# A change to a kernel

A Trainium2 kernel in raw Bass. Each change is traced through the code before it is run; then its result is given, and at the end why.

## The inputs

From the reference program:

~~~python
D_MODEL = 1024
BATCH = 1
SEQ = 512
DEPTH = 2
N_MIXERS = 4
HEAD_DIM = 64
N_HEADS = D_MODEL // HEAD_DIM
SWA_KV_HEADS = 4
SWA_WINDOW = 128
SWA_BLOCK = 128
NSA_KV_GROUPS = 2
NSA_CMP_LEN = 32
NSA_CMP_STRIDE = 16
NSA_SEL_LEN = 64
NSA_TOPK = 8
NSA_WINDOW = 512
NSA_QBLOCK = 64
NSA_FORCE_BONUS = 1.0e4
GLA_HEADS = 4
GLA_DK = D_MODEL // 2
GLA_DV = D_MODEL
GLA_GATE_RANK = 16
GLA_TAU = 16.0
GLA_CHUNK = 64
POOL_WINDOWS = (2, 4, 8, 16)
POOL_GROUP = D_MODEL // 4
MEM_LEN = 256
XATTN_HEADS = 4
FFN_DIM = 2816
DN_ALPHA = (2 * DEPTH) ** 0.25
DN_BETA = (8 * DEPTH) ** -0.25
LN_EPS = 1e-5
NEG_INF = -1e30
SWA_IN = N_HEADS * HEAD_DIM + 2 * SWA_KV_HEADS * HEAD_DIM
NSA_IN = N_HEADS * HEAD_DIM + 6 * NSA_KV_GROUPS * HEAD_DIM + 3 * N_HEADS
GLA_IN = 2 * GLA_DK + 2 * GLA_DV + GLA_GATE_RANK
kernel_name = 'hybrid_interleaved_deepnorm_macaron_block'
~~~

The reference program's inputs, by name, type and shape:

~~~text
x: float32 [1, 512, 1024]
mem: float32 [1, 256, 1024]
ln_g: float32 [2, 4, 1024]
ln_b: float32 [2, 4, 1024]
ffn1_w_gate: float32 [2, 1024, 2816]
ffn1_w_up: float32 [2, 1024, 2816]
ffn1_w_down: float32 [2, 2816, 1024]
ffn2_w_gate: float32 [2, 1024, 2816]
ffn2_w_up: float32 [2, 1024, 2816]
ffn2_w_down: float32 [2, 2816, 1024]
xattn_w_q: float32 [2, 1024, 1024]
xattn_w_kv: float32 [2, 1024, 2048]
xattn_w_o: float32 [2, 1024, 1024]
swa_w_in: float32 [1, 1024, 1536]
swa_sinks: float32 [1, 16]
swa_w_out: float32 [1, 1024, 1024]
nsa_w_in: float32 [1, 1024, 1840]
nsa_cmp_pos: float32 [1, 2, 32, 64]
nsa_cmp_w1: float32 [1, 2, 32, 64, 64]
nsa_cmp_w2: float32 [1, 2, 64, 64]
nsa_w_out: float32 [1, 1024, 1024]
gla_w_in: float32 [0, 1024, 3088]
gla_w_gate2: float32 [0, 16, 512]
gla_b_gate: float32 [0, 512]
gla_norm_g: float32 [0, 256]
gla_w_out: float32 [0, 1024, 1024]
pool_w: float32 [0, 4, 256, 256]
pool_scale: float32 [0, 1024]
~~~

## The kernel

This version passes the check below. Parts that the changes do not touch are left out, as marked.

~~~python
from contextlib import ExitStack
import numpy as np
import concourse.bass as bass
from concourse import mybir
ALU = mybir.AluOpType
ACT = mybir.ActivationFunctionType
AX = mybir.AxisListType
F32 = mybir.dt.float32
F32R = mybir.dt.float32r
I32 = mybir.dt.int32
P = 128
D = 1024
KC = D // P
SEQ = 512
NT = SEQ // P
MEM = 256
DEPTH = 2
HEADS = 16
FFN = 2816
FPARTS = (8, 7, 7)
NPAIR = sum(FPARTS)
NCMP = SEQ // 16 - 1
EPS = 1e-5
ALPHA = (2 * DEPTH) ** 0.25
MASKED = -1.0e34
# ... lines 26 to 32 stand in the diff
X_PARTS = (0, 1, 2, 4, 6, 8)
LAST = (3, 4, 5, 6, 7)
FILL = {0: ((0, 0, 1), (0, 1, 1), (0, 2, 2), (0, 4, 2), (0, 6, 1)),
        1: ((0, 7, 1), (0, 8, 2), (0, 10, 2), (0, 12, 2), (0, 14, 2)),
        2: ((1, 0, 1), (1, 1, 1), (1, 2, 1)),
        3: ((1, 3, 1), (1, 4, 1)),
        4: ((1, 5, 1), (1, 6, 1)),
        5: ((1, 8, 2), (1, 10, 2), (1, 12, 2), (1, 14, 2), (1, 7, 1))}
FILL_BEHIND = {1: (1, 3), 3: (3,), 4: (3,), 5: (1, 4)}
X_BANK = {0: (6, 4), 1: (6, 4), 4: (6, 5), 5: (6, 4)}
FILL_BANK = (5, 7)
MEMORY = {0: 1, 1: 2, 3: 3, 4: 4, 5: 5}
TOKENS = {"swa": {0: 1, 1: 2, 2: 3}, "nsa": {1: 2, 3: 3}}
OUT_BANK = (7, 6, 5)
UP_BANK = (2, 3, 4, 5)
FIRST_BANK = (2, 3, 4)
S_BANK = (4, 5, 6)
T_BANK = {"swa": (2, 3), "nsa": (2, 3, 1), "x": (2, 3)}
O_BANK = {"swa": (0,), "nsa": (0,), "x": (0, 1)}
SEEN = {"swa": ((3, 2, 1, 0),), "nsa": ((3, 2), (1, 0))}
TURNS = 6
Q_BANK = {"swa": (1, 7), "nsa": (7, 7)}
NSA_TOKENS = 2 * P + 3 * HEADS
NSA_Q = (-10, -7, -6, -4, -3, -2, -1, 1)
WITHIN = {"swa": (-1, 0, 1, 2, 4, 6), "nsa": (-10, -7, -6, -3, 7, 10, 13)}
SWA_Q = (-4, -4, -3, -2, 0, 0, 1, 2)
B_MEAN, B_RSTD, B_SHIFT, B_VAR = 0, 1, 2, 3
def head_pairs(kind):
    if kind == "swa":
        return [(i, i + 4) if e == 0 else (8 + i, 12 + i) for i in range(4) for e in range(2)]
    return [(c, c + 8) for c in range(8)]
def slope(head):
    return float(2.0 ** (-8.0 * (head + 1) / HEADS))
class Stage:
    def __init__(self, kind, layer, ln):
        self.kind, self.layer, self.ln = kind, layer, ln
        self.up, self.out, self.fill = [], [], []
# ... lines 70 to 81 left out
class Group:
    def __init__(self, count, n, pair, part, first, gate, up, base):
        self.count, self.n, self.pair, self.part, self.first = count, n, pair, part, first
        self.gate, self.up, self.base = gate, up, base
        self.i = pair - max(first, WHOLE)
# ... lines 87 to 90 left out
class Mixer:
    def __init__(self, kind):
# ... lines 93 to 97 left out
        for p in range(8):
            self.base.append(len(self.units))
            first = len(self.values)
            for br in (("swa",) if kind == "swa" else ("sel", "cmp", "win")):
# ... lines 102 to 111 left out
                for j in (3, 2, 1, 0):
                    need = n0 + 7 - 2 * j
                    whole = len(self.queries(j)) <= 2
                    for parts in ([[(0, j), (1, j)]] if whole else [[(0, j)], [(1, j)]]):
                        late = parts[0][0] if j == 0 and not whole else 0
# ... lines 117 to 121 left out
            self.values[first:] = sorted(self.values[first:], key=lambda v: v[-1].at)
# ... lines 123 to 128 left out
        self.after = [v[-1].at + behind for v in self.values]
# ... lines 130 to 176 left out
def plan():
# ... lines 178 to 182 left out
    for ln in range(NLN):
        layer, which = divmod(ln, 4)
        kind = ("ffn", ("swa", "nsa")[layer % 2], "x", "ffn")[which]
        st = Stage(kind, layer, ln)
        st.fill0 = fills
        if kind == "ffn":
            st.s0, st.g0, st.p0, st.groups = len(sizes), count, NPAIR * len([s for s in stages if s.kind == "ffn"]), []
            for part, nf in enumerate(FPARTS):
                st.up.append([(slab(), slab()) for _ in range(nf)])
                st.out.append([slab(nf) for _ in range(KC)])
                h0 = sum(FPARTS[:part])
                mine = [Group(count + p - max(h0, WHOLE), count - st.g0 + p - max(h0, WHOLE), p, part, h0,
                              *st.up[part][p - h0], st.s0 % SLOTS) for p in range(max(h0, WHOLE), h0 + nf)]
# ... lines 196 to 211 left out
def build(nc, io):
# ... lines 213 to 215 left out
    with ExitStack() as ctx:
# ... lines 217 to 221 left out
        x_hi = sb("x_hi", [P, KC, SEQ], F32R)
        x_lo = sb("x_lo", [P, KC, SEQ], F32R)
# ... lines 224 to 248 left out
        gated = [f2[:, 512 * i:512 * (i + 1)] for i in range(2)]
        hidden = [f2[:, 1024 + 512 * i:1536 + 512 * i] for i in range(2)]
# ... lines 251 to 274 left out
        comb = {1: (x_hi[:, 0:4, half[1]], x_lo[:, 0:4, half[1]]), 2: (rows4[0], rows4[1]), 3: (rows4[2], rows4[3]),
# ... lines 276 to 300 left out
        bank = [ctx.enter_context(nc.psum_tensor(f"bank{i}", [P, 512], F32)) for i in range(8)]
# ... lines 302 to 305 left out
        slab_done = sem("slab_done")
# ... lines 307 to 353 left out
        diff_ready, comb_hi, comb_lo = sem("diff_ready"), sem("comb_hi"), sem("comb_lo")
        of_pairs = {k: sem(k) for k in ("gated", "hidden", "hhi", "hlo")}
        for st in stages:
            if st.kind == "ffn":
                names = ()
            elif st.kind == "x":
                names = ("qhi", "qlo", "s", "nm", "p", "rinv", "pn", "t", "hi", "lo", "pv", "ohi", "olo")
            else:
                names = ("sink",) * (st.kind == "swa") + ("khi", "klo", "vhi", "vlo", "qhi", "qlo", "s", "add", "p", "rinv", "pn", "t", "ta", "td",
                         "pv", "ohi", "olo", "chain")
                if st.kind == "nsa":
                    names += ("stk", "stk2", "c1", "bsb", "hsum", "gelu", "c2", "chi", "clo", "gexp", "gate",
                              "zero", "post", "gated")
# ... lines 367 to 375 left out
        for st in ffns:
            for g in sum(st.groups, []):
                grouped[g.gate], grouped[g.up] = g, g
            for part in st.out:
                for j, s in enumerate(part):
                    turned_slot[s] = (st.s0 + j) % SLOTS
        def slot(s):
            return turned_slot.get(s, s % SLOTS)
        def plain(s):
            return s + 1 - len([x for x in grouped if x <= s])
        def same_slot(s):
            return max((x for x in range(s) if x not in grouped and slot(x) == slot(s)), default=None)
        def wait_lo(engine, s):
# ... lines 389 to 391 left out
            else:
                engine.wait_ge(lo_ready, plain(s) - before)
# ... lines 394 to 410 left out
        def by_token(st, b, i=None):
# ... lines 412 to 446 left out
        def _(sp):
            rows = {7: 0, 8: 0}
            for s, n in enumerate(sizes):
                if s >= RAW and s - RAW in grouped:
                    g = grouped[s - RAW]
                    if s - RAW == g.gate:
# ... lines 453 to 470 left out
        def _(pool):
            at = [0]
            def feed(upto):
                while at[0] <= min(upto, total - 1):
# ... lines 475 to 478 left out
                    pool.wait_ge(hi_ready, plain(s))
# ... lines 480 to 508 left out
            def base(st, j):
                pool.tensor_tensor(t[:, j, :], x_hi[:, j, :].bitcast(F32), x_lo[:, j, :].bitcast(F32),
                                   ALU.add).then_inc(base_in, 1)
            def ffn(st):
                feed(st.up[0][WHOLE - 1][1])
# ... lines 514 to 520 left out
            def out_bases(st, scratch, count, load=None):
                first = st.out[0][0]
                feed(first + 2)
                pool.wait_ge(scratch, count)
                for j in range(KC):
                    base(st, j)
                    if j == 2 or j >= 4:
                        feed(first + max(j, 3))
# ... lines 529 to 534 left out
            def mixer(st):
                z, M = st.sem, mixers[st.kind]
                order = kv_order(st.kind)
                if st.kind == "nsa":
                    pool.wait_ge(slab_done, plain(st.slab[order[0]] - 1))
# ... lines 540 to 557 left out
                for n in range(M.n + 1):
# ... lines 559 to 567 left out
                    if u.br == "cmp":
                        pool.tensor_tensor(r8.rearrange("p (a b h) -> p a b h", a=2, b=2),
                                           q8.rearrange("p (a b h) -> p a b h", a=2, b=2),
                                           gates[:, :, 2 * u.p:2 * u.p + 2].rearrange("p (b a) h -> p a b h", a=2),
                                           ALU.mult).then_inc(z["gated"], 1)
                        pool.wait_ge(z["gated"], u.p + 1)
# ... lines 574 to 600 left out
            def norm(st):
                first = (st.fill[-1][2] if st.fill else st.out[-1])[-1] + 1
                for j in range(KC):
                    if j == 0:
                        feed(first + (2 if len(st.fill) < 3 else 1))
                    elif j == 1:
                        feed(first + 2)
                    elif j == 6:
                        feed(first + 3)
                    pool.wait_ge(x_full, kept(stages[st.ln + 1], j))
                    pool.tensor_tensor(x_lo[:, j, :], t[:, j, :], x_hi[:, j, :].bitcast(F32),
# ... lines 612 to 628 left out
        def _(act):
            at = [0]
            def feed(upto):
                while at[0] <= min(upto, total - 1):
# ... lines 633 to 637 left out
                    if same_slot(s) is not None:
                        act.wait_ge(slab_done, plain(same_slot(s)))
# ... lines 640 to 658 left out
            for k in range(KC):
                act.wait_ge(x_in[(0, 1, 2, 2, 3, 3, 4, 4)[k]], 16)
                act.activation(x_hi[:, k, :], t[:, k, :], ACT.Copy).then_inc(xhi_ready, 1)
                if k == 0:
                    feed(0)
            feed(1)
            act.dma_start(lng[:], io["ln_g"]).then_inc(consts_in, 16)
            act.dma_start(lnb[:], io["ln_b"]).then_inc(consts_in, 16)
            act.dma_start(sinks[:], io["sinks"]).then_inc(consts_in, 16)
            act.dma_start(cw2[:], io["cmp_w2"]).then_inc(consts_in, 16)
            def memory_in():
                act.dma_start(mem_raw, io["mem"]).then_inc(mem_in, 16)
            def memory_round(n):
                act.wait_ge(mem_in, 16 * n)
                act.activation(mem_hi, mem_raw, ACT.Copy).then_inc(mem_hi_ready, 1)
            def ffn(st):
                z = st.sem
                def gate(pair):
                    act.wait_ge(slab_done, plain(st.up[0][pair][0]))
                    if pair >= 2:
                        act.wait_ge(z["hidden"], st.p0 + pair - 1)
                    act.activation(gated[pair % 2], bank[UP_BANK[2 * pair % 4]][:], ACT.Silu).then_inc(z["gated"], 1)
                def hi(pair, first):
                    act.wait_ge(z["hidden"], st.p0 + pair + 1)
                    act.activation(h_hi[:, pair - first, :], hidden[pair % 2], ACT.Copy).then_inc(z["hhi"], 1)
                def comb_round(i, order):
                    act.wait_ge(diff_ready, 4 * ffns.index(st) + order + 1)
                    act.activation(comb[i][0], diff[i - 1], ACT.Copy).then_inc(comb_hi, 1)
                def gate_round(g):
                    landed(act, g.gate)
                    if g.i:
                        act.wait_ge(m2, g.count)
# ... lines 691 to 704 stand in the diff
                    landed(act, g.up)
                    if g.i >= 2:
                        act.wait_ge(m4, g.count - 1)
                    else:
                        act.wait_ge(slab_done, plain(st.out[g.part - 1][7] if g.part else st.s0 + 3))
                    act.activation(w_up(g)[0], raw_half(g.up, 1), ACT.Copy).then_inc(up_hi, 1)
                def keep1(g):
                    act.wait_ge(m1, g.count + 1)
                    act.activation(snaps(g, 0), bank_a(g)[:, 0:256], ACT.Copy).then_inc(snap1, 1)
                def keep2(g):
                    act.wait_ge(m6, g.count + 1)
                    act.activation(snaps(g, 1), bank_a(g)[:, 0:256], ACT.Copy).then_inc(snap2, 1)
                def keep3(g):
                    act.wait_ge(m5, g.count + 1)
                    act.activation(snaps(g, 2), bank_a(g)[:, 0:256], ACT.Copy).then_inc(snap3, 1)
                def silu_first(g):
                    act.wait_ge(first_out, g.count + 1)
                    own = gated[g.pair % 2][:, half[0]]
                    act.activation(own, own, ACT.Silu)
                def silu_second(g):
                    act.wait_ge(m3, g.count + 1)
                    act.wait_ge(z["hidden"], st.p0 + g.pair - 1)
# ... lines 727 to 747 stand in the diff
                    for g in mine:
                        if before and before is not begin:
                            keep3(before)
                        if g is not begin:
                            keep1(g)
                        if g.next:
                            gate_round(g.next)
                        if before:
                            silu_second(before)
                        if g.next:
                            pair_round(g.next, 0)
                        keep2(g)
                        if g.next:
                            if g is begin:
                                keep3(g)
                            pair_round(g.next, 1)
                        else:
                            feed(st.out[part][0])
                        if before:
                            hi(before.pair, before.first)
                        silu_first(g)
                        if g.next:
                            up_round(g.next)
                        before = g
                    feed(st.out[part][1])
                    keep3(before)
                    silu_second(before)
                    feed(st.out[part][2])
                    hi(before.pair, before.first)
                    after = st.groups[part + 1][0] if part + 1 < len(FPARTS) else None
                    if not after and st.ln in MEMORY:
# ... lines 779 to 781 left out
                    for j in range(KC):
# ... lines 783 to 785 left out
                        if after and j == 5:
                            gate_round(after)
                            pair_round(after, 0)
                        elif after and j == 6:
                            pair_round(after, 1)
# ... lines 791 to 807 left out
            def norm(st):
                n0 = KC * st.ln
                done = [0]
                def fill(upto):
                    while done[0] < min(upto, len(st.fill)):
                        lay, c, ss = st.fill[done[0]]
                        act.wait_ge(slab_done, plain(ss[-1]))
# ... lines 815 to 836 left out
                for j in range(KC):
# ... lines 838 to 841 left out
                    else:
                        act.activation(x_hi[:, j, :], st.x_at(t, bank, j), ACT.Identity, bias=b).then_inc(xhi_ready, 1)
# ... lines 844 to 883 left out
            def mixer(st):
                z, M = st.sem, mixers[st.kind]
                sl = st.slab
                if st.kind == "swa":
                    feed(sl["v1"])
                    for c in range(2):
                        act.wait_ge(slab_done, plain(sl[f"ks{c}"]))
                        for half in range(2):
                            keys_round(st, 2 * c + half, bank[FIRST_BANK[c]])
                    act.wait_ge(slab_done, plain(sl["q0"]))
                    q_round(st, M, 0, bank[FIRST_BANK[2]])
                    feed(sl["q2"])
                else:
                    feed(sl["q0"] - 1)
                    for n, name in enumerate(("kc", "vc")):
                        act.wait_ge(slab_done, plain(sl[name]))
# ... lines 900 to 903 left out
                    for n, name in enumerate(("ks", "kw")):
                        act.wait_ge(slab_done, plain(sl[name]))
# ... lines 906 to 910 left out
                    act.wait_ge(slab_done, plain(sl["q0"]))
# ... lines 912 to 933 left out
                for n in range(M.end):
# ... lines 935 to 941 left out
                    if st.kind == "swa" and n == max(TOKENS["swa"]):
                        act.wait_ge(slab_done, plain(sl["v1"]))
# ... lines 944 to 948 left out
                    for p in M.q_rounded(n):
                        act.wait_ge(slab_done, plain(sl[f"q{p}"]))
# ... lines 951 to 958 left out
            def values_nsa(st, k):
# ... lines 960 to 964 left out
                else:
                    act.wait_ge(slab_done, plain(st.slab["gl"]))
# ... lines 967 to 988 left out
            def cross(st):
                z, sl = st.sem, st.slab
                def q_copy(c):
# ... lines 992 to 994 left out
                    act.wait_ge(slab_done, plain(sl[f"q{c}"]))
                    act.activation(h_hi[:, 4 + 2 * (h % 2) + f, :], b[:], ACT.Copy, scale=1 / 16).then_inc(z["qhi"], 1)
                def turned(h, j):
# ... lines 998 to 1000 left out
                    act.activation(pt[:, j, :], bank[T_BANK["x"][j]][:], ACT.Copy).then_inc(z["hi"], 1)
# ... lines 1002 to 1039 left out
        def _(dve):
# ... lines 1041 to 1044 left out
            def remainder(s):
                dve.wait_ge(hi_ready, plain(s))
                dve.tensor_tensor(w_lo[:, slot(s), :], w_raw[:, s % RAW, :], w_hi[:, slot(s), :].bitcast(F32),
                                  ALU.subtract).then_inc(lo_dve, 1)
            for k in range(KC):
                dve.wait_ge(xhi_ready, k + 1)
                dve.tensor_tensor(x_lo[:, k, :], t[:, k, :], x_hi[:, k, :].bitcast(F32),
# ... lines 1052 to 1054 left out
            def out_chunk(st, part, j):
# ... lines 1056 to 1064 left out
                if not last:
                    dve.wait_ge(slab_done, plain(st.out[part][j]))
# ... lines 1067 to 1075 left out
                if j == 0:
                    dve.wait_ge(slab_done, plain(st.out[part][0]))
# ... lines 1078 to 1092 left out
                dve.wait_ge(slab_done, plain(st.out[part][j]))
# ... lines 1094 to 1114 left out
            def norm(st):
# ... lines 1116 to 1136 left out
                def lo(j):
                    dve.wait_ge(xhi_ready, KC * (st.ln + 1) + j + 1)
                    dve.wait_ge(scaled, n0 + j + 1)
                    dve.scalar_tensor_tensor(out=x_lo[:, j, :], in0=st.x_at(t, bank, j), scalar=lnb[:, st.ln, j:j + 1],
                                             in1=x_hi[:, j, :].bitcast(F32), op0=ALU.add,
                                             op1=ALU.subtract).then_inc(x_ready, 1)
# ... lines 1143 to 1163 left out
                for j in range(KC):
                    scale(j)
                    if j and st is not final and not st.keeps:
                        lo(j - 1)
# ... lines 1168 to 1172 left out
                if st is not final and not st.keeps:
                    lo(KC - 1)
                fill(len(st.fill))
            def ffn(st):
                z = st.sem
                def hid(pair, up, scalar):
                    if pair >= 2:
                        dve.wait_ge(z["hhi"], st.p0 + pair - 1)
                        dve.wait_ge(z["hlo"], st.p0 + pair - 1)
                    dve.wait_ge(z["gated"], st.p0 + pair + 1)
                    dve.scalar_tensor_tensor(out=hidden[pair % 2], in0=gated[pair % 2], scalar=scalar, in1=up, op0=ALU.mult,
                                             op1=ALU.mult).then_inc(z["hidden"], 1)
                def whole(pair):
                    dve.wait_ge(slab_done, plain(st.up[0][pair][1]))
                    hid(pair, bank[UP_BANK[(2 * pair + 1) % 4]][:], 0.5)
                def lo(pair, first):
                    dve.wait_ge(z["hhi"], st.p0 + pair + 1)
                    dve.tensor_tensor(h_lo[:, pair - first, :], hidden[pair % 2], h_hi[:, pair - first, :].bitcast(F32),
                                      ALU.subtract).then_inc(z["hlo"], 1)
                d0 = 4 * ffns.index(st)
                def differences(which):
                    k1, k2 = t[:, 0:4, :], t[:, 4:8, :]
                    if which == 1:
                        dve.tensor_tensor(diff[0], k1[:, :, half[0]], k1[:, :, half[1]], ALU.subtract).then_inc(diff_ready, 1)
                    elif which == 2:
                        dve.wait_ge(diff_ready, d0 + 1)
                        dve.scalar_tensor_tensor(out=diff[1], in0=diff[0], scalar=-1.0, in1=k2[:, :, half[1]], op0=ALU.mult,
                                                 op1=ALU.subtract).then_inc(diff_ready, 1)
                    elif which == 3:
                        dve.tensor_tensor(diff[2], k2[:, :, half[1]], k1[:, :, half[1]], ALU.subtract).then_inc(diff_ready, 1)
                    else:
                        dve.wait_ge(diff_ready, d0 + 2)
                        dve.scalar_tensor_tensor(out=diff[3], in0=diff[1], scalar=-1.0, in1=k2[:, :, half[0]], op0=ALU.mult,
                                                 op1=ALU.subtract).then_inc(diff_ready, 1)
                def comb_rest(i, order):
                    dve.wait_ge(comb_hi, d0 + order + 1)
                    dve.tensor_tensor(comb[i][1], diff[i - 1], comb[i][0].bitcast(F32), ALU.subtract).then_inc(comb_lo, 1)
                def sums_first(g):
                    landed(dve, g.up)
# ... lines 1212 to 1214 left out
                    dve.tensor_tensor(wsum[:, 1024:1536], raw_half(g.up, 0), raw_half(g.up, 1), ALU.add).then_inc(wsum_ready, 1)
                    landed(dve, g.gate)
                    dve.tensor_tensor(wsum[:, 512:1024], raw_half(g.gate, 0), raw_half(g.up, 0),
                                      ALU.add).then_inc(wsum_ready, 1)
                def sums_second(g):
                    dve.wait_ge(wsum_ready, 4 * g.count + 1)
                    dve.tensor_tensor(wsum[:, 0:512], wsum[:, 1024:1536], raw_half(g.gate, 0), ALU.add).then_inc(wsum_ready, 1)
                    dve.wait_ge(wsum_ready, 4 * g.count + 3)
                    dve.tensor_tensor(wsum[:, 1536:2048], wsum[:, 0:512], raw_half(g.gate, 1), ALU.add).then_inc(wsum_ready, 1)
                def gate_rest(g):
                    dve.wait_ge(gate_hi, g.count + 1)
                    hi, lo = w_gate(g)
                    dve.tensor_tensor(lo, raw(g.gate), hi.bitcast(F32), ALU.subtract).then_inc(gate_lo, 1)
                def pair_rest(g):
                    hi, rest = w_pair(g, 0)
                    dve.wait_ge(pair_hi, 2 * g.count + 1)
                    dve.tensor_tensor(rest, wsum[:, 0:1024], hi.bitcast(F32), ALU.subtract).then_inc(pair_lo, 1)
                def late_rest(g):
                    hi, rest = w_pair(g, 1)
                    dve.wait_ge(pair_hi, 2 * g.count + 2)
                    dve.tensor_tensor(rest, wsum[:, 1024:2048], hi.bitcast(F32), ALU.subtract).then_inc(late_lo, 1)
                def up_rest(g):
                    hi, rest = w_up(g)
                    dve.wait_ge(up_hi, g.count + 1)
                    dve.tensor_tensor(rest, raw_half(g.up, 1), hi.bitcast(F32), ALU.subtract).then_inc(up_lo, 1)
                def first(g):
                    dve.wait_ge(snap1, g.count + 1)
                    dve.wait_ge(m2, g.count + 1)
                    dve.tensor_tensor(gated[g.pair % 2][:, half[0]], snaps(g, 0), bank_b(g)[:, half[1]],
                                      ALU.add).then_inc(first_out, 1)
                def up2(g):
                    dve.wait_ge(snap3, g.count + 1)
                    dve.wait_ge(m7, g.count + 1)
                    dve.tensor_tensor(bank_b(g)[:, half[1]], snaps(g, 2), bank_b(g)[:, half[0]], ALU.add).then_inc(up2_out, 1)
                def up1(g):
                    dve.wait_ge(snap2, g.count + 1)
                    dve.wait_ge(m4, g.count + 1)
                    dve.tensor_tensor(bank_b(g)[:, half[0]], snaps(g, 1), bank_b(g)[:, half[0]], ALU.add).then_inc(up1_out, 1)
                    dve.wait_ge(up1_out, g.count + 1)
                    hid(g.pair, bank_b(g)[:], -0.5)
                begin = st.groups[0][0]
                if st.ln:
# ... lines 1257 to 1281 stand in the diff
                    for g in mine:
                        if before:
                            up2(before)
                        if g.i == 1:
                            first(g)
                        if g.next:
                            sums_first(g.next)
                        if g.i != 1 and g is not begin:
                            first(g)
                        if g.next:
                            sums_second(g.next)
                            if g is not begin:
                                gate_rest(g.next)
                            pair_rest(g.next)
                        if before:
                            up1(before)
                        if g.next:
                            late_rest(g.next)
                        if before:
                            lo(before.pair, before.first)
                        if g.next:
                            up_rest(g.next)
                        before = g
                    up2(before)
                    up1(before)
                    lo(before.pair, before.first)
                    after = st.groups[part + 1][0] if part + 1 < len(FPARTS) else None
                    for j in range(KC):
                        out_chunk(st, part, j)
                        if after and j == 4:
                            sums_first(after)
                            sums_second(after)
                        elif after and j == 5:
                            gate_rest(after)
# ... lines 1316 to 1318 left out
                    if after:
                        up_rest(after)
# ... lines 1321 to 1336 left out
            def mixer(st):
# ... lines 1338 to 1371 left out
                def gate(k):
                    g = gates[:, NT - 1 - k, :]
                    dve.wait_ge(z["gexp"], k + 1)
                    link(dve.tensor_scalar(g, g, 1.0, None, ALU.add))
                    dve.reciprocal(g, g).then_inc(z["gate"], 1)
                    dve.wait_ge(z["gate"], k + 1)
                if st.kind == "nsa":
                    gate(0)
                    gate(1)
# ... lines 1381 to 1395 left out
                def biased(u):
# ... lines 1397 to 1420 left out
                    if st.kind == "swa":
                        bias, first = dist[:, 896 - w:896], nsinks[:, 2 * u.p + u.half:2 * u.p + u.half + 1]
# ... lines 1423 to 1425 left out
                    else:
                        bias, first, dst = dist[:, 512 - w:512], 3.0e38, dst[:, 0:w]
                    dve.tensor_tensor_reduce(dst, src[:, 0:w], bias, -slope(h), first, ALU.add, ALU.min,
                                             negm[:, c:c + 1]).then_inc(z["add"], 1)
                for n in range(M.end):
                    if n < M.n:
                        biased(M.units[n])
                    if st.kind == "nsa" and n - 3 in TOKENS["nsa"]:
                        gate(TOKENS["nsa"][n - 3])
# ... lines 1435 to 1443 left out
                    if st.kind == "swa" and n == max(TOKENS["swa"]):
                        dve.wait_ge(slab_done, plain(st.slab["v1"]))
# ... lines 1446 to 1456 left out
            def cross(st):
# ... lines 1458 to 1467 left out
                for h in range(4):
# ... lines 1469 to 1478 left out
                    for j in range(2):
                        dve.wait_ge(z["hi"], 2 * h + j + 1)
                        dve.tensor_tensor(pt[:, 2 + j, :], bank[T_BANK["x"][j]][:], pt[:, j, :].bitcast(F32),
                                          ALU.subtract).then_inc(z["lo"], 1)
# ... lines 1483 to 1499 left out
        def _(pe):
            def chunk(s, dst, m_hi, m_lo, k, n, moving=SEQ):
# ... lines 1502 to 1507 left out
                if k == n - 1:
                    last.then_inc(slab_done, 1)
            def product(s, dst, m_hi, m_lo, n):
                for k in range(n):
                    chunk(s, dst, m_hi, m_lo, k, n)
            def together(st, group):
                group = [(s, dst, 2 * (n == 2)) for n, (s, dst) in enumerate(group)]
                for k in range(KC):
                    w = slice(k * P, (k + 1) * P)
                    pe.wait_ge(xhi_ready, KC * st.ln + k + 1)
                    for s, dst, behind in group:
                        if k == 0:
                            pe.wait_ge(hi_ready, plain(s))
                        pe.matmul(dst, w_hi[:, slot(s), w], x_hi[:, k, :], start=k == 0, stop=False)
                    if k == KC - 1:
                        break
                    for s, dst, behind in group:
# ... lines 1525 to 1527 left out
                        if m >= 0:
                            pe.matmul(dst, w_lo[:, slot(s), m * P:(m + 1) * P], x_hi[:, m, :], start=False, stop=False)
                    pe.wait_ge(x_ready, KC * st.ln + k + 1)
                    for s, dst, behind in group:
                        pe.matmul(dst, w_hi[:, slot(s), w], x_lo[:, k, :], start=False, stop=False)
                for s, dst, behind in group:
                    for m in range(KC - 1 - behind, KC):
                        pe.matmul(dst, w_lo[:, slot(s), m * P:(m + 1) * P], x_hi[:, m, :], start=False, stop=False)
                    pe.wait_ge(x_ready, KC * (st.ln + 1))
                    pe.matmul(dst, w_hi[:, slot(s), (KC - 1) * P:KC * P], x_lo[:, KC - 1, :], start=False,
                              stop=True).then_inc(slab_done, 1)
            def alone(st, s, dst):
                pe.wait_ge(hi_ready, plain(s))
                for k in range(KC):
                    pe.wait_ge(xhi_ready, KC * st.ln + k + 1)
                    pe.matmul(dst, w_hi[:, slot(s), k * P:(k + 1) * P], x_hi[:, k, :], start=k == 0, stop=False)
                wait_lo(pe, s)
                for k in range(KC):
                    pe.matmul(dst, w_lo[:, slot(s), k * P:(k + 1) * P], x_hi[:, k, :], start=False, stop=False)
                for k in range(KC):
                    pe.wait_ge(x_ready, KC * st.ln + k + 1)
                    last = pe.matmul(dst, w_hi[:, slot(s), k * P:(k + 1) * P], x_lo[:, k, :], start=False,
                                     stop=k == KC - 1)
                last.then_inc(slab_done, 1)
            def first_slab(s, dst):
                pe.wait_ge(pool_set, 5)
                warm(10)
                pe.wait_ge(hi_ready, plain(s))
                for k in range(KC + 2):
                    if k < KC:
                        pe.wait_ge(xhi_ready, k + 1)
                        pe.matmul(dst, w_hi[:, slot(s), k * P:(k + 1) * P], x_hi[:, k, :], start=k == 0, stop=False)
                    if 1 <= k <= KC:
                        pe.wait_ge(x_ready, k)
                        pe.matmul(dst, w_hi[:, slot(s), (k - 1) * P:k * P], x_lo[:, k - 1, :], start=False, stop=False)
                    if k == 2:
                        wait_lo(pe, s)
                    if k >= 2:
                        last = pe.matmul(dst, w_lo[:, slot(s), (k - 2) * P:(k - 1) * P], x_hi[:, k - 2, :], start=False,
                                         stop=k == KC + 1)
                last.then_inc(slab_done, 1)
            def by_pass(s, dst):
                pe.wait_ge(hi_ready, plain(s))
                for k in range(KC):
                    pe.matmul(dst, w_hi[:, slot(s), k * P:(k + 1) * P], x_hi[:, k, :], start=k == 0, stop=False)
                for k in range(KC):
                    pe.matmul(dst, w_hi[:, slot(s), k * P:(k + 1) * P], x_lo[:, k, :], start=False, stop=False)
                wait_lo(pe, s)
                for k in range(KC):
                    last = pe.matmul(dst, w_lo[:, slot(s), k * P:(k + 1) * P], x_hi[:, k, :], start=False,
                                     stop=k == KC - 1)
                last.then_inc(slab_done, 1)
            def token_major(ss, b, i, src_hi, src_lo, width):
# ... lines 1581 to 1583 left out
                for k in range(KC):
                    if width == NSA_TOKENS:
                        w = slice(k * width, (k + 1) * width)
                        hi, lo = [m[:, a:a + len(ss), :].rearrange("p s d -> p (s d)")[:, w] for m in (w_hi, w_lo)]
                        dst = b
                    else:
                        w = slice(k * P, (k + 1) * P)
                        hi, lo = w_hi[:, a:a + len(ss), w], w_lo[:, a:a + len(ss), w]
                        dst = b.rearrange("p (s d) -> p s d", d=P)
                    pe.matmul(dst, src_hi[:, k, rows], hi, start=k == 0, stop=False)
                    pe.matmul(dst, src_lo[:, k, rows], hi, start=False, stop=False)
                    last = pe.matmul(dst, src_hi[:, k, rows], lo, start=False, stop=k == KC - 1)
                return last
            def out_slab(st, part, j, chunks):
# ... lines 1598 to 1601 left out
                for k in chunks:
# ... lines 1603 to 1611 left out
                    if j == 0 or (st.kind != "ffn" and j < 3):
                        pe.wait_ge(z["hlo"] if st.kind == "ffn" else z["olo"], (st.p0 if st.kind == "ffn" else 0) + h0 + k + 1)
                    chunk(s, bank[OUT_BANK[j % 3]][:], h_hi, h_lo, k, n)
            def fill_slabs(st, m, chunks=range(KC)):
# ... lines 1616 to 1634 left out
                if KC - 1 in chunks:
                    last.then_inc(slab_done, 2)
# ... lines 1637 to 1677 left out
                pe.wait_ge(lead_ready, st.ln + 1)
                pe.matmul(bank[B_SHIFT][:], ones8[:], lead, start=True, stop=True).then_inc(shift_ready, 1)
            def out(st, part, begun):
                n = FPARTS[part] if st.kind == "ffn" else KC
                for j in range(KC):
                    out_slab(st, part, j, range(begun.get(j, 0), n))
                    if j == (1 if st.kind == "ffn" else 2) and part == len(st.out) - 1:
                        shift(st)
            def quarter(dst, w, i, moving, begin, rest, done):
                hi, lo = w
                m_hi, m_lo = moving
                columns = [slice(512 * i + P * k, 512 * i + P * k + P) for k in range(4)]
                for k, c in enumerate(columns):
                    pe.matmul(dst, hi[:, c], m_hi[:, k, :], start=begin and k == 0, stop=False, skip_group_check=True)
                for k, c in enumerate(columns):
                    pe.matmul(dst, hi[:, c], m_lo[:, k, :], start=False, stop=False, skip_group_check=True)
                pe.wait_ge(*rest)
                for k, c in enumerate(columns):
                    last = pe.matmul(dst, lo[:, c], m_hi[:, k, :], start=False, stop=k == 3, skip_group_check=True)
                last.then_inc(done, 1)
            def x_block(rows, cols):
                k = slice(4 * rows, 4 * rows + 4)
                return x_hi[:, k, half[cols]], x_lo[:, k, half[cols]]
            def ffn(st):
                z = st.sem
                c0 = 4 * ffns.index(st)
                def prod1(g):
                    if g.n == 1:
                        pe.wait_ge(z["hidden"], st.p0 + WHOLE)
                    else:
                        pe.wait_ge(z["gated"], st.p0 + max(g.pair - 1, WHOLE))
# ... lines 1709 to 1715 stand in the diff
                    pe.wait_ge(pair_hi, 2 * g.count + 2)
# ... lines 1717 to 1729 stand in the diff
                def prod6(g):
                    if g.n == 0:
                        pe.wait_ge(comb_lo, c0 + 1)
                    pe.wait_ge(snap1, g.count + 1)
                    pe.wait_ge(pair_hi, 2 * g.count + 1)
                    quarter(bank_a(g)[:, 0:256], w_pair(g, 0), 0, comb[2], False, (pair_lo, g.count + 1), m6)
                def prod7(g):
                    if g.n == 0:
                        pe.wait_ge(comb_lo, c0 + 2)
                    pe.wait_ge(first_out, g.count + 1)
                    quarter(bank_b(g)[:, half[0]], w_pair(g, 0), 1, comb[3], False, (pair_lo, g.count + 1), m7)
                group = [(st.up[0][0][0], bank[2][:]), (st.up[0][0][1], bank[3][:]), (st.up[0][1][0], bank[4][:])]
                if st.ln:
                    together(st, group)
                else:
                    first_slab(*group[0])
                    by_pass(*group[1])
# ... lines 1747 to 1756 stand in the diff
                        prod1(g)
                        prod2(g)
                        if before:
                            prod3(before)
                        prod6(g)
                        if before:
                            prod4(before)
                        prod7(g)
                        prod5(g)
                        before = g
                    out_slab(st, part, 0, range(0, 3))
                    prod3(before)
                    out_slab(st, part, 0, range(3, 5))
                    prod4(before)
                    out_slab(st, part, 0, range(5, nf - 1))
                    out_slab(st, part, 1, range(0, 3))
                    out(st, part, {0: nf - 1, 1: 3})
            def fill_banks(st):
                if st.ln:
                    before = stages[st.ln - 1]
                    if before.fill:
                        pe.wait_ge(fill_lo, before.fill0 + len(before.fill))
            def q_chunk(st, M, p, k):
                if k == 0:
                    if st.kind == "nsa":
                        pe.wait_ge(st.sem["qlo"], 2 * p)
                    elif p > 2:
                        pe.wait_ge(st.sem["qlo"], 2 * p - 2)
                    if p == 1 and st.kind == "nsa":
                        pe.wait_ge(st.sem["gexp"], 1)
                    elif p == 2 and st.kind == "swa":
                        pe.wait_ge(st.sem["vlo"], 1)
                chunk(st.slab[f"q{p}"], bank[M.q_bank(p)][:], x_hi, x_lo, k, KC)
# ... lines 1790 to 1837 left out
            def values(st, M, v):
# ... lines 1839 to 1850 left out
                begin, end = v == M.first_value(p), v == M.last_value(p)
                ring = len(O_BANK[st.kind])
                if begin and p >= ring:
                    pe.wait_ge(z["olo"], p - ring + 1)
                elif begin and p == 0 and st.kind == "swa":
                    pe.wait_ge(z["vhi"], 1)
                    pe.wait_ge(z["vlo"], 1)
                elif begin and p == 0:
# ... lines 1859 to 1868 left out
                for n, (half, j, probs) in enumerate(parts):
                    rows, i0 = slice(64 * half, 64 * half + 64), M.queries(j)[0]
                    o = dst[rows, P * i0:P * (i0 + len(M.queries(j)))]
                    last = pe.matmul(o, vals[:, b, j, rows], probs, start=begin and n < 2, stop=end and n >= len(parts) - 2,
                                     skip_group_check=True)
                last.then_inc(z["pv"], 1)
            def mixer(st):
                z, M, sl = st.sem, mixers[st.kind], st.slab
                if st.kind == "swa":
                    alone(st, sl["ks0"], bank[2][:])
                    product(sl["ks1"], bank[3][:], x_hi, x_lo, KC)
                    product(sl["q0"], bank[4][:], x_hi, x_lo, KC)
# ... lines 1881 to 1883 left out
                else:
                    together(st, [(sl["kc"], bank[2][:]), (sl["vc"], bank[3][:]), (sl["ks"], bank[4][:])])
                    fill_banks(st)
                    product(sl["kw"], bank[5][:], x_hi, x_lo, KC)
                    product(sl["q0"], bank[6][:], x_hi, x_lo, KC)
# ... lines 1889 to 1938 left out
            def tokens(st, k):
                sl = st.slab
                if st.kind == "swa":
                    last = token_major([sl["v0"], sl["v1"]], bank[k // 2][:, 256 * (k % 2):256 * (k % 2) + 256], k, x_hi, x_lo,
                                       256)
                    if k == NT - 1:
                        last.then_inc(slab_done, 2)
                    return
                last = token_major([sl["vs"], sl["vw"], sl["gl"]], bank[(7, 0, 1, 2)[k]][:, 0:NSA_TOKENS], NT - 1 - k, x_hi,
                                   x_lo, NSA_TOKENS)
                if k == NT - 1:
                    last.then_inc(slab_done, 3)
# ... lines 1951 to 1956 left out
            def cross(st):
                z, sl = st.sem, st.slab
                alone(st, sl["q0"], bank[2][:])
                product(sl["q1"], bank[3][:], x_hi, x_lo, KC)
                product(sl["q2"], bank[4][:], x_hi, x_lo, KC)
                fill_banks(st)
                def q(c):
                    if c >= 5:
                        pe.wait_ge(z["qlo"], c - 1)
                    product(sl[f"q{c}"], bank[(7, 6)[c % 2]][:], x_hi, x_lo, KC)
# ... lines 1967 to 1982 left out
                def turn_x(h, j):
                    pe.wait_ge(z["pn"], 4 * h + 4)
                    if h:
                        pe.wait_ge(z["lo"], 2 * h - 1 + j)
# ... lines 1987 to 1992 left out
                def values_x(h, f):
# ... lines 1994 to 1996 left out
                    for j in range(2):
                        pe.wait_ge(z["lo"], 2 * h + j + 1)
# ... lines 1999 to 2042 left out
def lay_out(a):
    w8, w7 = [], []
    mem_slabs = [slabs(w) for w in a["xattn_w_kv"]]
    def ffn(i, gate, up, down):
        g, u = slabs(a[gate][i]), slabs(a[up][i])
# ... lines 2048 to 2053 left out
    def mixer(kind):
        w_in, w_out = a[kind + "_w_in"][0], a[kind + "_w_out"][0]
        heads = [h for pair in head_pairs(kind) for h in pair]
# ... lines 2057 to 2087 left out
    swa_heads = [h for pair in head_pairs("swa") for h in pair]
# ... lines 2089 to 2092 left out
    after = np.concatenate([pos[:, :, 1:], np.zeros_like(pos[:, :, :1])], 2)
# ... lines 2094 to 2116 left out
~~~

## The check

Each version is built for the chip and then run in the instruction-level simulator with its race detector on. The run must end, and the outputs must be finite and agree with the reference within bounds. A version can fail by a data race, a semaphore race, a deadlock, NaN or inf, wrong values, a read of memory that it has not written, or a refusal by the build. The simulator fills memory that was never written with NaN and refuses most reads of bytes that still belong to an earlier tile.

## Change 1, to the kernel above

~~~diff
--- before.py
+++ after.py
@@ -26,7 +26,7 @@
 EMPTY = -1.0e29
 SLOTS = 4
 RAW = 3
-WHOLE = 3
+WHOLE = 2
 SLAB = KC * P
 NLN = 4 * DEPTH
 KEEPS = (2, 3, 6)
@@ -691,14 +691,14 @@
                     elif g.part:
                         act.wait_ge(slab_done, plain(st.out[g.part - 1][4]))
                     else:
-                        act.wait_ge(slab_done, plain(st.s0 + 4))
+                        act.wait_ge(slab_done, plain(st.s0))
                     act.activation(w_gate(g)[0], raw(g.gate), ACT.Copy).then_inc(gate_hi, 1)
                 def pair_round(g, second):
                     act.wait_ge(wsum_ready, 4 * g.count + 3 + second)
                     if g.i >= 2:
                         act.wait_ge((m7, m3)[second], g.count - 1)
                     elif g.i == 1:
-                        act.wait_ge(slab_done, plain(st.out[g.part - 1][6] if g.part else st.s0 + 5))
+                        act.wait_ge(slab_done, plain(st.out[g.part - 1][6] if g.part else st.s0 + 2))
                     act.activation(w_pair(g, second)[0], wsum[:, 1024 * second:1024 * second + 1024],
                                    ACT.Copy).then_inc(pair_hi, 1)
                 def up_round(g):
@@ -727,21 +727,19 @@
                     act.activation(gated[g.pair % 2][:, half[1]], bank_a(g)[:, 0:256], ACT.Silu).then_inc(z["gated"], 1)
                 begin = st.groups[0][0]
                 feed(st.up[0][WHOLE - 1][1])
+                comb_round(2, 1)
+                gate_round(begin)
                 gate(0)
-                comb_round(2, 1)
+                pair_round(begin, 0)
                 hi(0, 0)
                 gate(1)
                 comb_round(3, 2)
+                pair_round(begin, 1)
                 hi(1, 0)
+                keep1(begin)
+                act.wait_ge(slab_done, plain(st.s0 + 3))
+                comb_round(1, 0)
                 comb_round(4, 3)
-                pair_round(begin, 0)
-                gate_round(begin)
-                gate(2)
-                pair_round(begin, 1)
-                hi(2, 0)
-                keep1(begin)
-                act.wait_ge(slab_done, plain(st.s0 + 5))
-                comb_round(1, 0)
                 up_round(begin)
                 for part, mine in enumerate(st.groups):
                     before = None
@@ -1257,25 +1255,23 @@
                     dve.wait_ge(x_full, kept(st, KC - 1))
                 differences(1)
                 differences(2)
-                differences(3)
-                whole(0)
-                lo(0, 0)
-                comb_rest(2, 0)
-                differences(4)
-                whole(1)
-                lo(1, 0)
-                comb_rest(3, 1)
+                gate_rest(begin)
                 sums_first(begin)
                 sums_second(begin)
-                comb_rest(4, 2)
-                gate_rest(begin)
+                whole(0)
+                comb_rest(2, 0)
                 pair_rest(begin)
-                whole(2)
+                lo(0, 0)
+                differences(3)
+                whole(1)
+                first(begin)
+                comb_rest(3, 1)
                 late_rest(begin)
-                lo(2, 0)
-                first(begin)
-                comb_rest(1, 3)
+                lo(1, 0)
+                comb_rest(1, 2)
                 gate_rest(begin.next)
+                differences(4)
+                comb_rest(4, 3)
                 up_rest(begin)
                 for part, mine in enumerate(st.groups):
                     before = None
@@ -1709,7 +1705,7 @@
                     pe.wait_ge(gate_hi, g.count + 1)
                     quarter(bank_a(g)[:, 0:256], w_gate(g), 0, x_block(0, 0), True, (gate_lo, g.count + 1), m1)
                 def prod2(g):
-                    pe.wait_ge(z["hidden"], st.p0 + max(g.pair - 1, 2))
+                    pe.wait_ge(z["hidden"], st.p0 + max(g.pair - 1, WHOLE - 1))
                     quarter(bank_b(g)[:, half[1]], w_gate(g), 1, x_block(1, 0), True, (gate_lo, g.count + 1), m2)
                 def prod3(g):
                     pe.wait_ge(snap3, g.count + 1)
@@ -1717,13 +1713,13 @@
                     quarter(bank_a(g)[:, 0:256], w_pair(g, 1), 1, x_block(1, 1), False, (late_lo, g.count + 1), m3)
                 def prod4(g):
                     if g.n == 0:
-                        pe.wait_ge(comb_lo, c0 + 3)
+                        pe.wait_ge(comb_lo, c0 + 4)
                     pe.wait_ge(up_hi, g.count + 1)
                     pe.wait_ge(up2_out, g.count + 1)
                     quarter(bank_b(g)[:, half[0]], w_up(g), 0, comb[4], False, (up_lo, g.count + 1), m4)
                 def prod5(g):
                     if g.n == 0:
-                        pe.wait_ge(comb_lo, c0 + 4)
+                        pe.wait_ge(comb_lo, c0 + 3)
                     pe.wait_ge(snap2, g.count + 1)
                     pe.wait_ge(pair_hi, 2 * g.count + 2)
                     quarter(bank_a(g)[:, 0:256], w_pair(g, 1), 0, comb[1], False, (late_lo, g.count + 1), m5)
@@ -1747,10 +1743,6 @@
                     by_pass(*group[2])
                 fill_banks(st)
                 product(st.up[0][1][1], bank[5][:], x_hi, x_lo, KC)
-                pe.wait_ge(z["gated"], st.p0 + 1)
-                product(st.up[0][2][0], bank[2][:], x_hi, x_lo, KC)
-                pe.wait_ge(z["hidden"], st.p0 + 1)
-                product(st.up[0][2][1], bank[3][:], x_hi, x_lo, KC)
                 for part, nf in enumerate(FPARTS):
                     before = None
                     for g in st.groups[part]:
~~~

### Trace

1. The diff, hunk by hunk.
 - `WHOLE` goes from 3 to 2, so pair 2 becomes the first grouped pair and slabs s0+4 and s0+5 become its raw gate and up. `plain`, `grouped` and `g.i` follow.
 - `gate_round` for the first group waits on slab s0 instead of s0+4. `pair_round` for `g.i == 1` waits on s0+2 instead of s0+5.
 - The ScalarE prologue is reordered. `gate(2)` and `hi(2, 0)` go, and `comb_round` runs 2, 3, 1, 4.
 - The VectorE prologue is reordered. `whole(2)` and `lo(2, 0)` go, `differences(4)` moves near the end, and `comb_rest` runs 2, 3, 1, 4.
 - `prod2` uses `WHOLE - 1`. `prod4` and `prod5` swap their `comb_lo` counts.
 - TensorE loses the two products of pair 2 with their waits on `gated` and `hidden`.

2. Slab numbers for part 0: pair 0 is s0 and s0+1, pair 1 is s0+2 and s0+3, and pair 2 is now raw s0+4 and s0+5. With `max(first, WHOLE)` = 2, begin is pair 2 with n = 0 and i = 0. Its successor is pair 3 with n = 1 and i = 1. Take the first FFN, so begin.count = 0, next.count = 1 and d0 = 0.

3. Does `gate_round(begin)` overwrite weights still being read? It waits with `act.wait_ge(slab_done, plain(st.s0))`. Later parts wait on `st.out[g.part - 1][4]`, whose slot is base+0, so the gate target appears to be the slot of s0. No later whole slab now reuses that slot in part 0, since s0+4 is grouped. The definition of `w_gate` is left out; the printed waits agree with the new number.

4. For `pair_round` with i = 1, later parts wait on out slab 6, at base+2. The new s0+2 is the slab at base+2, and s0+1 finishes before it in `together`. `pair_round` with i = 0 carries no slab wait in any version, so its target cannot be judged from the printed lines. The `w_pair` definition is left out.

5. PSUM for begin. `prod1` with n = 0 waits for `gated` of max(1, 2) = 2, so both Silu reads have ended. `prod2` waits for `hidden` of max(1, 1) = 1, so `whole(0)` has read its up bank. `prod1` with n = 1 waits for `hidden` 2. `prod2` at pair 3 waits for max(2, 1) = 2. These bounds match a two-pair bank rotation; `bank_a` and `bank_b` are left out.

6. The `gated` buffers: begin uses `gated[0]`. `first(begin)` writes it after `whole(0)` has read it: it waits for `m2` 1, and `prod2(begin)`, which raises `m2`, has waited for `hidden` 1. `silu_second(begin)` waits `hidden` >= 1. This closes.

7. The comb counts. ScalarE increments `comb_hi` for comb 2, 3, 1, 4. VectorE calls `comb_rest(2, 0)`, `(3, 1)`, `(1, 2)`, `(4, 3)`, which wait for 1, 2, 3 and 4. `comb_lo` therefore reaches 3 with comb 1 and 4 with comb 4. `prod5` uses `comb[1]` at c0 + 3 and `prod4` uses `comb[4]` at c0 + 4. The numbers agree.

8. Can the two prologues both be walked to their ends? ScalarE starts with `comb_round(2, 1)`, needing `diff_ready` 2, which VectorE supplies by `differences(1)` and `(2)`. `gate_round(begin)` sets `gate_hi` to 1. VectorE then passes `gate_rest(begin)`, and `sums_first` and `sums_second` bring `wsum_ready` to 4.

9. ScalarE runs `gate(0)` and then `pair_round(begin, 0)`, which needs `wsum_ready` 3. `whole(0)` gives `hidden` 1. VectorE passes `comb_rest(2, 0)` and `pair_rest(begin)`, ScalarE runs `hi(0, 0)`, and `lo(0, 0)` follows. `differences(3)` makes `diff_ready` 3. `gate(1)` makes `gated` 2, so `whole(1)` passes. `comb_round(3, 2)` has its 3, and `pair_round(begin, 1)` has `wsum_ready` 4.

10. `first(begin)` needs `snap1` 1 and `m2` 1. ScalarE reaches `keep1(begin)` after `hi(1, 0)`, whose `hidden` 2 is already given. TensorE gives `m1` and `m2` with the waits of step 5 met. VectorE goes on through `comb_rest(3, 1)`, `late_rest(begin)` and `lo(1, 0)`. ScalarE's `comb_round(1, 0)` needs only `diff_ready` 1 and slab s0+3, so `comb_rest(1, 2)` passes with `comb_hi` 3.

11. The next VectorE lines are, in order:
 `gate_rest(begin.next)`
 `differences(4)`
 `comb_rest(4, 3)`
 `up_rest(begin)`.
 The first holds `dve.wait_ge(gate_hi, g.count + 1)`, here `gate_hi` >= 2. The next ScalarE lines are `comb_round(4, 3)`, then `up_round(begin)`, then the loop. `comb_round` holds `act.wait_ge(diff_ready, 4 * ffns.index(st) + order + 1)`, here `diff_ready` >= 4.

12. Who raises `gate_hi` to 2? The printed increment is in `gate_round`, and the call for begin.next is `if g.next: gate_round(g.next)` in the ScalarE loop, after `comb_round(4, 3)`. Who raises `diff_ready` to 4? The four increments are in `differences`, and the fourth is in `differences(4)`, after `gate_rest(begin.next)`. Could either queue pass its blocked instruction? The Trainium skill's PSUM page says the ScalarE and VectorE queues are strict FIFO. ScalarE waits for VectorE's later instruction, and VectorE for ScalarE's later one.

13. Was the cycle there before the change? The removed lines place `differences(4)` right after `lo(0, 0)`, well ahead of `gate_rest(begin.next)`, so ScalarE could clear `comb_round(4, 3)` and `up_round(begin)` and reach the loop. The move of `differences(4)` below that wait creates the cycle. TensorE cannot break it: `prod4(begin)` needs `comb_lo` 4, and no matmul increments either semaphore.

14. Weighing. The cycle between `gate_hi` and `diff_ready` occurs on every schedule, in the first FFN, before any group has been finished. The slot and bank questions of steps 3 to 5 are at most possible faults, and the printed waits speak for them. The forecast is that ScalarE and VectorE stop for ever in the first FFN prologue.

Verdict before the run: it deadlocks (chance of passing: 3 in 100).

### Result

The version deadlocked.

~~~text
DeadlockException: Deadlock detected!
simulate(): machine quiescent with 22 timeline(s) still parked — deadlock:
  core 0 I-1025: parked on SemWait { wait: SyncWait { sync_type: semaphore, id: 103, ant_name: Some("hi_ready"), wait_mode: sem_ge_imm, wait_value: Some(5), wait_reg: None }, receive_overhead_ns: 35 }
  core 0 I-11996: parked on SemWait { wait: SyncWait { sync_type: semaphore, id: 166, ant_name: Some("snap2"), wait_mode: sem_ge_imm, wait_value: Some(1), wait_reg: None }, receive_overhead_ns: 12 }
  core 0 I-2106: parked on SemWait { wait: SyncWait { sync_type: semaphore, id: 171, ant_name: Some("diff_ready"), wait_mode: sem_ge_imm, wait_value: Some(4), wait_reg: None }, receive_overhead_ns: 8 }
[cut]
~~~

## Trying a fix

Steps 11 to 13 found this fault. The printed wait for diff_ready at 4 matches comb_round(4, 3); hi_ready at 5 and snap2 at 1 are waits for work beyond it. The gate_hi wait is not visible, as the message is cut. differences(4) must precede gate_rest(begin.next).

~~~diff
--- before.py
+++ after.py
@@ -1270,6 +1270,6 @@
                 lo(1, 0)
                 comb_rest(1, 2)
+                differences(4)
                 gate_rest(begin.next)
-                differences(4)
                 comb_rest(4, 3)
                 up_rest(begin)
~~~

VectorE now raises diff_ready to 4 before it waits for gate_hi at 2. ScalarE can pass comb_round(4, 3) and up_round(begin), enter the loop and raise gate_hi. The combination order and comb_lo counts stay as they are. The move stays behind comb_rest(1, 2), and differences(4) writes only diff[3], which the other three calls do not write. The main risk is a slot, bank or raw-buffer fault in left-out lines that the deadlock hid; a pass remains likelier. Chance of passing: 77 in 100.

The patched version passed the check.

The pass confirms that the swap clears the deadlock in the simulator; it was not run on a chip. It cures the cycle and gives up no part of the change: only `gate_rest(begin.next)` waits behind one more VectorE instruction. The try's "must precede" is too strong: calling `gate_round(begin.next)` before `comb_round(4, 3)` on ScalarE would also break this cycle. Reading `hi_ready` as later work rests on left-out lines.

## Why change 1 failed

The deciding rule is that a wait at the head of a strict FIFO queue holds back every later increment of that queue; two such waits, each needing an increment behind the other, never end. The waits come from the code, the queue order from the Trainium skill's PSUM page. Before the change, `differences(4)` stood ahead of `gate_rest(begin.next)`, which protected these lines. A chip would hang too by that rule (not run).

The trace in hindsight. The forecast was right, and steps 11 to 13 decided it.

Step 13 misplaces one line: among the removed lines `differences(4)` stands right after `comb_rest(2, 0)`, not right after `lo(0, 0)`. Its point holds, since the call still came well ahead of `gate_rest(begin.next)`.

Step 3 says that no later whole slab reuses the slot of s0 in part 0. That holds for gate and up slabs only: by `turned_slot`, out slabs 0 and 4 of part 0 take that slot again. This does not bear on the deadlock.

Steps 3, 4 and 5 rested in part on left-out definitions (`w_gate`, `w_pair`, `bank_a`, `bank_b`). The failing run does not settle those slot and bank doubts. The patched version passes with the same `WHOLE`, slab waits and `prod` waits, so in the simulator they cause no failure.

To carry over. When prologue lines of two in-order engines are reordered, list for each wait the call that raises its semaphore and check that this call is not queued behind a wait whose own raising call stands, directly or through other engines, behind the first wait. A call for the next group deserves this most when its producer sits in the loop after the prologue.
